# A change to a kernel

A Trainium2 kernel in raw Bass. Each change is traced through the code before it is run; then its result is given, and at the end why.

## The inputs

From the reference program:

~~~python
D_MODEL = 1024
BATCH = 1
SEQ = 2048
DEPTH = 1
CHUNK = 64
Q_BLOCK = 128
EPS = 1e-6
N_HEADS_A = 8
N_KV_A = 2
HEAD_DIM = 64
ROT_DIM = HEAD_DIM // 4
ROPE_THETA = 500000.0
N_IDX_HEADS = 8
IDX_DIM = 32
IDX_ROT_DIM = IDX_DIM // 4
TOPK_MAX = 256
WIDTH_A = N_HEADS_A * HEAD_DIM
POOL_WINDOWS = (2, 4, 8, 16)
N_POOL_GROUPS = 4
POOL_GROUP_DIM = 128
WIDTH_B = N_POOL_GROUPS * POOL_GROUP_DIM
N_BRANCHES = 2
SPLIT_SIZES = (
    WIDTH_A,
    N_KV_A * HEAD_DIM,
    N_KV_A * HEAD_DIM,
    N_IDX_HEADS * IDX_DIM,
    IDX_DIM,
    N_IDX_HEADS,
    WIDTH_A,
    WIDTH_B,
    WIDTH_B,
    N_BRANCHES * D_MODEL,
)
D_IN = int(sum(SPLIT_SIZES))
SPLIT_POINTS = [int(s) for s in np.cumsum(SPLIT_SIZES)[:-1]]
N_Q_HEADS = 8
N_KV_HEADS = 2
GQ = N_Q_HEADS // N_KV_HEADS
WINDOW = 128
BLOCK = 128
ROPE_THETA_2 = 10000.0
D_A = N_Q_HEADS * HEAD_DIM
D_KV = N_KV_HEADS * HEAD_DIM
CHUNK_2 = 128
N_GROUPS = 4
D_B = D_MODEL // 2
GROUP_W = D_B // N_GROUPS
NEG = -1e30
def setup_inputs(seed=0):
    out = dict(first_inputs(seed))
    for name, value in second_inputs(seed + 1).items():
        if name != "x":
            out[name + "_2"] = value
    return out
def setup_inputs(seed=0):
    import zlib
    import numpy as np
    out = dict(_drawn_inputs(seed))
    spreads = {}
    factors = {'norm_g': 5.422,
     'merge_bias': 8.0,
     'q_norm_g': 8.0,
     'k_norm_g': 8.0,
     'g_post_2': 33.744,
     'sinks_2': 200.0,
     'ln_v_g_2': 64.0,
     'ln_v_b_2': 200.0,
     'b_ada_2': 8.0,
     'g_pre_2': 8.0,
     'b_s_2': 33.89,
     'w_proj_a_2': 6.49}
    for name, (base, spread) in spreads.items():
        noise = np.random.default_rng([zlib.crc32(name.encode()), seed]).standard_normal(out[name].shape)
        drawn = base * np.exp(spread * noise) if base else spread * noise
        out[name] = __import__('jax').numpy.asarray(drawn.astype(out[name].dtype))
    for name, factor in factors.items():
        out[name] = (out[name] * factor).astype(out[name].dtype)
    return out
~~~

## The kernel

This version passes the check below. Parts that the changes do not touch are left out, as marked.

~~~python
from contextlib import ExitStack
import numpy as np
import concourse.bass as bass
from concourse import mybir
ALU = mybir.AluOpType
ACT = mybir.ActivationFunctionType
F32 = mybir.dt.float32
F32R = mybir.dt.float32r
BF16 = mybir.dt.bfloat16
F16 = mybir.dt.float16
I32 = mybir.dt.int32
U32 = mybir.dt.uint32
AX = mybir.AxisListType.X
DS = bass.ds
P = 128
SEQ = 2048
D = 1024
T = SEQ // P
KD = D // P
BANK = 512
GROUPS = SEQ // BANK
HD = 64
NH = 8
NKV = 2
REP = NH // NKV
# ... lines 26 to 31 left out
LOWEST = -3.0e38
# ... lines 33 to 35 left out
THIRD = 356
Q2, K2, V2, ZA2, UB2, VB2, ZB2, GA2 = 0, 512, 640, 768, 1280, 1792, 2304, 2816
WINDOWS = (2, 4, 8, 16)
HALO = 16
# ... lines 40 to 43 left out
    for theta, half in FREQS:
        out.append(np.float32(theta) ** (-np.arange(half, dtype=np.float32) / np.float32(half)))
    return [float(v) for v in np.concatenate(out)]
class Counter:
    def __init__(self, eng, sem, base=0):
        self.eng, self.sem, self.base, self.n = eng, sem, base, 0
    def __call__(self, ins):
        ins.then_inc(self.sem, 1)
        self.n += 1
        self.eng.wait_ge(self.sem, self.base + self.n)
# ... lines 54 to 76 left out
        with nc.allow_non_contiguous_dma(reason="a few KB of parameters"):
            sp.dma_start(c.gcol[:], c.norm_g.rearrange("o (k p) -> p (o k)", p=P)).then_inc(gcol_loaded, 16)
    def load_positions(sp):
        with nc.allow_non_contiguous_dma(reason="a few KB of parameters"):
# ... lines 81 to 83 left out
        with nc.allow_non_contiguous_dma(reason="a few KB of parameters"):
# ... lines 85 to 118 left out
        step = Counter(dve, dve_chain)
# ... lines 120 to 126 left out
        parts = [6.28125]
# ... lines 128 to 133 left out
        for part in parts:
# ... lines 135 to 138 left out
        step(nc.vector.scalar_tensor_tensor(out=mirrored[:], in0=ang[:], scalar=-1.0, in1=ang[:],
                                            op0=ALU.mult, op1=ALU.min))
# ... lines 141 to 159 left out
    def step(u):
        for offset, stage in stages:
            t = u - offset
            if 0 <= t < T:
                stage(t, t % 2, t // 2)
# ... lines 165 to 181 left out
def phase_tokens(c, stack, second):
    SCALE, H, PROJECT, HEADS, PACK, TURN = range(6)
    nc = c.nc
    sb, ps, sem = c.alloc(stack, "t2" if second else "t1")
# ... lines 186 to 191 left out
        width = 1280
        half = HD // 2
# ... lines 194 to 196 left out
        width = 3 * THIRD
        half = HD // 8
# ... lines 199 to 223 left out
        unread = sb("unread", [P, BANK], BF16)
# ... lines 225 to 240 left out
    w_loaded = [sem(f"w_loaded{k}") for k in range(KD)]
# ... lines 242 to 253 left out
    SEED = 2
# ... lines 255 to 662 left out
BATCHES = [((15, 11, 5), (13, 9, 7, 3)), ((14, 10, 4), (12, 8, 6, 2))]
NB = 7
NACT = 3
KEYS = 1024
def phase_first(c, stack):
    nc = c.nc
    sb, ps, sem = c.alloc(stack, "p1")
# ... lines 670 to 675 left out
    N_HALF = len(PLACES)
    N_UNITS = 2 * N_HALF
    SLOTS_W, NPR, NO = 3, 4, 4
# ... lines 679 to 681 left out
        half, at = divmod(n, N_HALF)
# ... lines 683 to 693 left out
    TILES = [list(a) + list(b) for a, b in BATCHES]
# ... lines 695 to 698 left out
    IDX_UNITS = [(0, 15), (52, 72)]
    TRY_UNITS = [(15, 52), (72, 106)]
# ... lines 701 to 707 left out
        lo, hi = IDX_UNITS[half]
        return max(0, (hi - lo) * KD * (x + 1 - FROM[half]) // (N_HEADS - FROM[half]))
    def beside_head(half, x, lag):
        lo, hi = IDX_UNITS[half]
        return [n for n in range(lo, hi) if slices(half, x - lag - 1) < (n - lo + 1) * KD <= slices(half, x - lag)]
    def beside_try(half, j):
        lo, hi = TRY_UNITS[half]
# ... lines 715 to 729 left out
    side = sb("side", [P, 2, SEQ], BF16)
# ... lines 731 to 748 left out
    w_loaded = [sem("w_even"), sem("w_odd")]
    w_hi_done, w_lo_done = sem("w_hi_done"), [sem(f"w_lo_done{n}") for n in range(SLOTS_W)]
    unit_done, evac_done, mul_done = sem("unit_done"), sem("evac_done"), sem("mul_done")
    stored = [sem(f"stored{n}") for n in range(NO)]
# ... lines 753 to 764 left out
    with nc.Block() as block:
# ... lines 766 to 848 left out
        def _(pool):
            nc.gpsimd.memset(edge[:], 0.0).then_inc(edge_zero, 1)
            pool.wait_ge(edge_zero, 1)
            nc.gpsimd.memset(edge[0:CHUNK, 2 * P - CHUNK:2 * P], NEG).then_inc(edge_ready, 1)
            for m in range(2 * CHUNKS):
                if not in_index(m):
                    pool.wait_ge(w_hi_done, m + 1)
                    for e in split_try(m):
                        if e % TRIES < TRIES - 1:
                            pool.wait_ge(cand_ready, e + 2)
                    for k in range(0, KD, 2):
                        last = nc.gpsimd.tensor_tensor(w_lo[:, m % SLOTS_W, k:k + 2], w_raw[:, m % 2, k:k + 2],
                                                       f32(w_hi[:, m % SLOTS_W, k:k + 2]), ALU.subtract)
                    last.then_inc(w_lo_done[m % SLOTS_W], 1)
# ... lines 863 to 930 left out
        def _(dve):
# ... lines 932 to 1002 left out
            def make_mask(half, b, step):
# ... lines 1004 to 1014 left out
                nc.vector.scalar_tensor_tensor(out=keep[:, 0:n], in0=ranks[:, 0:n], scalar=room[:, b:b + 1], in1=s,
                                               op0=ALU.is_le, op1=ALU.subtract).then_inc(tied, 1)
# ... lines 1017 to 1042 left out
        def _(pe):
            def products(n, k):
# ... lines 1045 to 1053 left out
                hi, lo = hT[:, 0, k, g * BANK:(g + 1) * BANK], hT[:, 1, k, g * BANK:(g + 1) * BANK]
# ... lines 1055 to 1083 left out
                for k in range(KD):
                    products(n, k)
def phase_attention(c, stack):
# ... lines 1087 to 1097 stand in the diff
    prob = sb("prob", [P, NPROB * REP, SEQ], F32)
    tops = sb("tops", [P, STATS, GROUPS], F32)
    top = sb("top", [P, STATS], F32)
    minus = sb("minus", [P, STATS], F32)
    total = sb("total", [P, STATS], F32)
    inv = sb("inv", [P, STATS], F32)
# ... lines 1104 to 1119 stand in the diff
        n = (i + 1) * P
        return [(k0, min(BANK, n - k0)) for k0 in range(0, n, BANK)]
    KEYS = [sum(i + 1 for i, _ in TURNS[:turn]) for turn in range(N_TURNS + 1)]
    PIECES = [sum(REP * len(pieces(i)) for i, _ in TURNS[:turn]) for turn in range(N_TURNS + 1)]
    TILES = [(turn, j) for turn, (i, _) in enumerate(TURNS) for j in range(i + 1)]
# ... lines 1125 to 1131 stand in the diff
            n = (i + 1) * P
            if col + n > SEQ:
                b, col = b + 1, 0
            out.append((b, col))
            col += n
        return out
    BINS = packed()
# ... lines 1139 to 1141 left out
        return KEYS[max(t for t in range(N_TURNS) if BINS[t][0] == b) + 1] if b >= 0 else 0
    def place(turn, r):
        b, col = BINS[turn]
# ... lines 1145 to 1147 left out
    def feeding():
# ... lines 1149 to 1152 left out
        for turn, (i, _) in enumerate(TURNS):
# ... lines 1154 to 1156 left out
            for x, (r, m) in enumerate(items):
# ... lines 1158 to 1164 left out
                for q in range(REP) if turn < BATCHED else [r]:
                    exps_at[min(step + 1, KEYS[turn])].append((turn, q))
                inverts_at[min(step + 2, KEYS[turn])].append((turn, r))
        return scores_at, exps_at, inverts_at
    SCORES_AT, EXPS_AT, INVERTS_AT = feeding()
# ... lines 1170 to 1177 stand in the diff
    with nc.Block() as block:
        @block.sync
        def _(sp):
            def load(i):
                s = i % NQ
                if i >= NQ:
                    sp.wait_ge(read, PIECES[2 * (i - NQ + 1)])
                sp.dma_start(f32(qT[:, s]).rearrange("p h t -> p (h t)"), c.qT[i]).then_inc(q_loaded[s], 16)
                sp.dma_start(mask[:, s, 0:(i + 1) * P], c.mask[i * P:(i + 1) * P, 0:(i + 1) * P]).then_inc(q_loaded[s], 16)
            def load_z(turn):
                i, g = TURNS[turn]
                if turn >= 2:
# ... lines 1190 to 1218 stand in the diff
        def _(pool):
            def normalise(turn, r):
                n = (TURNS[turn][0] + 1) * P
                pool.wait_ge(inv_done, negations(turn, r))
                if turn < BATCHED:
                    (at, col), st = place(turn, 0), (turn * REP) % STATS
                    p, f = prob[:, at:at + REP, col:col + n], spread(inv[:, st:st + REP], 2, n)
                else:
                    (at, col), st = place(turn, r), (turn * REP + r) % STATS
                    p, f = prob[:, at, col:col + n], inv[:, st:st + 1].to_broadcast([P, n])
                nc.gpsimd.tensor_tensor(p, p, f, ALU.mult).then_inc(normed, 1)
            for n in range(N_TILES + 1):
                for turn, r in INVERTS_AT[n]:
                    normalise(turn, r)
        @block.vector
        def _(dve):
            def scores(turn, r, m):
# ... lines 1236 to 1240 left out
                if g == 0 and r == 0 and m == 0:
                    dve.wait_ge(q_loaded[i % NQ], 32 * (i // NQ + 1))
# ... lines 1243 to 1245 left out
                nc.vector.tensor_tensor_reduce(out=prob[:, at, col + k0:col + k0 + n], in0=s_ps[unit % NS][:, 0:n],
                                               in1=mask[:, i % NQ, k0:k0 + n], scale=1.0, scalar=LOWEST, op0=ALU.add,
                                               op1=ALU.max, accum_out=tops[:, st, m:m + 1]).then_inc(read, 1)
# ... lines 1249 to 1257 left out
                nc.vector.tensor_reduce(top[:, st:st + 1], tops[:, st, 0:m + 1], AX, ALU.max).then_inc(maxed, 1)
# ... lines 1259 to 1261 left out
            def invert(turn, r):
                head = turn * REP + r
                st = head % STATS
# ... lines 1265 to 1268 left out
                lo = st - r if turn < BATCHED else st
                nc.vector.reciprocal(inv[:, lo:st + 1], total[:, lo:st + 1]).then_inc(inv_done, 1)
            def finish(turn):
                s = turn % 2
                dve.wait_ge(weighed, KEYS[turn + 1])
# ... lines 1274 to 1287 stand in the diff
        @block.scalar
        def _(act):
            def exponential(turn, r):
                n = (TURNS[turn][0] + 1) * P
                head = turn * REP + r
                st, (at, col) = head % STATS, place(turn, r)
                act.wait_ge(negated, negations(turn, r))
                if head >= STATS:
                    before, q = divmod(head - STATS, REP)
                    act.wait_ge(inv_done, negations(before, q))
                p = prob[:, at, col:col + n]
                nc.scalar.activation(p, p, ACT.Exp, bias=minus[:, st:st + 1], scale=SCALE, accum_out=total[:, st:st + 1]
                                     ).then_inc(exped, 1)
            def copy_keys(n):
                act.wait_ge(turned, n + 1)
# ... lines 1303 to 1308 stand in the diff
                copy_keys(n)
        @block.tensor
        def _(pe):
            def scores(turn, r, m):
# ... lines 1313 to 1315 left out
                if g == 0 and r == 0 and m == 0:
                    pe.wait_ge(q_loaded[i % NQ], 32 * (i // NQ + 1))
                    if i % 4 == 0:
                        pe.wait_ge(k_loaded, 16 * (i // 4 + 1))
                if unit >= NS:
                    pe.wait_ge(read, unit - NS + 1)
# ... lines 1322 to 1325 left out
            def turn_keys(n):
# ... lines 1327 to 1329 left out
                if n >= NT:
                    pe.wait_ge(copied, n - NT + 1)
                for r in range(REP):
                    at, col = place(turn, r)
                    last = nc.tensor.transpose(t_ps[n % NT][:, r, :], prob[:, at, col + j * P:col + (j + 1) * P], c.ident[:])
                last.then_inc(turned, 1)
            def weigh(n):
                turn, j = TILES[n]
                i, g = TURNS[turn]
# ... lines 1339 to 1514 stand in the diff
    wa, wb, wo = (c.w_proj_a_2, c.w_proj_b_2, c.w_out_2) if second else (c.w_branch_a, c.w_branch_b, c.w_out)
    x_dram = c.x1 if second else c.x
    out_dram = c.out[0] if second else c.x1
    KB = KD // 2
# ... lines 1519 to 1521 left out
    NO = 4
# ... lines 1523 to 1528 left out
    src = sb("src", [P, 2, BANK], F32)
# ... lines 1530 to 1541 left out
    w_loaded, w_hi_done, w_lo_done = [sem(f"w_loaded{n}") for n in range(KD)], sem("w_hi_done"), sem("w_lo_done")
    raw_loaded = [sem(f"raw_loaded{x}") for x in range(RING)]
    src_loaded, g_loaded = [sem("s_even"), sem("s_odd")], [sem("g_even"), sem("g_odd")]
# ... lines 1545 to 1549 left out
    y_hi_done, y_lo_done, produced, out_done = sem("y_hi_done"), sem("y_lo_done"), sem("produced"), sem("out_done")
    x_loaded, stored = [sem("x_even"), sem("x_odd")], [sem("st_even"), sem("st_odd")]
    squared, meaned, powered, scaled = sem("squared"), sem("meaned"), sem("powered"), sem("scaled")
    ON_DVE = range(0, KD, 2)
    def part(w, k):
# ... lines 1555 to 1557 left out
    def wait_low(eng, x):
        if x in ON_DVE:
            eng.wait_ge(lo_done[0], ON_DVE.index(x) + 1)
# ... lines 1561 to 1564 left out
    def o_ps(t):
        return b_ps[t % NO][:].rearrange("p j n -> p (j n)")
    with nc.Block() as block:
        @block.sync
        def _(sp):
            def load_src(x):
                tg, k = divmod(x, KD)
                cols = slice(tg * BANK, (tg + 1) * BANK)
# ... lines 1573 to 1575 left out
                sp.dma_start(raw(x), branch[:, cols]).then_inc(raw_loaded[x] if x < RING else src_loaded[x % 2], 16)
            def load_weights(n):
                for half, w in enumerate((wa, wb)):
                    sp.dma_start(part(w_raw, n)[:, half * KB:(half + 1) * KB],
                                 w[0, :, n * P:(n + 1) * P].rearrange("(k p) n -> p k n", p=P)).then_inc(w_loaded[n], 16)
            def load_gates(u):
# ... lines 1582 to 1584 left out
                sp.dma_start(gates[:, u % 2], c.gT.rearrange("(b d) p t -> d p b t", b=2)[dc, :, :, tg * BANK:(tg + 1) * BANK]
                             ).then_inc(g_loaded[u % 2], 16)
# ... lines 1587 to 1622 left out
        def _(pool):
            def low(t):
                pool.wait_ge(y_hi_done, t + 1)
                nc.gpsimd.tensor_tensor(y_lo[:, t % 2], tile(t), f32(y_hi[:, t % 2]), ALU.subtract).then_inc(y_lo_done, 1)
            for x in range(GROUPS * KD):
                if x not in ON_DVE:
                    pool.wait_ge(hi_done, x + 1)
                    nc.gpsimd.tensor_tensor(in_lo[:, x % RING], raw(x), f32(in_hi[:, x % RING]), ALU.subtract
                                            ).then_inc(lo_done[1], 1)
            low(0)
            low(1)
            for k in range(1, KD - 1, 2):
                pool.wait_ge(wo_hi_done, k + 1)
                nc.gpsimd.tensor_tensor(part(w_lo, k), part(w_raw, k), f32(part(w_hi, k)), ALU.subtract
                                        ).then_inc(wo_lo_done[k], 1)
            for t in range(T):
                if t >= 1 and t + 1 < T:
                    low(t + 1)
                if second:
                    s = t % 2
                    pool.wait_ge(squared, t + 1)
                    nc.gpsimd.tensor_tensor(stat[:, s, 1:2], stat[:, s, 0:1], c.eps[:, 0:1], ALU.add).then_inc(meaned, 1)
                    pool.wait_ge(meaned, t + 1)
                    nc.gpsimd.tensor_tensor(stat[:, s, 2:3], stat[:, s, 1:2], c.minus_half[:, 0:1], ALU.pow).then_inc(powered, 1)
# ... lines 1647 to 1776 left out
def phase_second(c, stack):
    nc = c.nc
    sb, ps, sem = c.alloc(stack, "p2")
# ... lines 1780 to 1782 left out
    COLUMN = {"z": ZA2, "u": UB2, "b": ZB2, "g": GA2}
# ... lines 1784 to 1787 left out
    N_HALF = len(PLACES)
    N_UNITS = 2 * N_HALF
    SLOTS_W, NPR, NO = 3, 3, 4
    def unit_of(n):
        half, at = divmod(n, N_HALF)
# ... lines 1793 to 1803 left out
    PAIRS = REP // 2
    WIN = 2 * P
    TURNS = [(i, g) for i in range(T) for g in range(NKV)]
# ... lines 1807 to 1809 left out
    NT = 4
# ... lines 1811 to 1813 left out
        return sum(len(key_tiles(i)) for i, _ in TURNS[:turn])
    def turn_at(n, first):
        half, at = divmod(n, N_HALF)
# ... lines 1817 to 1837 left out
    pt = sb("pt", [P, NT, REP, P], F32)
    z = sb("z", [P, 2, PAIRS, P], F32)
    aT = sb("aT", [P, 2, PAIRS, P], F32)
# ... lines 1841 to 1843 left out
    o_ps = ps("o_ps", [P, PAIRS * P])
    h_loaded = [[sem(f"h_loaded{g}{k}") for k in range(KD)] for g in range(UNITS)]
    w_loaded = [sem("w_even"), sem("w_odd")]
# ... lines 1847 to 1849 left out
    stored = [sem(f"stored{n}") for n in range(NO)]
    sv_loaded = [sem("sv_even"), sem("sv_odd")]
    tile_loaded, z_loaded = [sem("tile_even"), sem("tile_odd")], [sem("zl_even"), sem("zl_odd")]
# ... lines 1853 to 1855 left out
    turned, copied, weighed, gated = sem("turned"), sem("copied"), sem("weighed"), sem("gated")
# ... lines 1857 to 1863 left out
    with nc.Block() as block:
# ... lines 1865 to 1889 left out
            def load_z(turn):
                i, g = TURNS[turn]
                for k in (2 * g, 2 * g + 1):
                    n = (i // 8) * N_HALF + PLACES.index((k, (i % 8) // 4))
                    slot, used = out_slot(n)
                    sp.wait_ge(stored[slot], 16 * (used + 1))
                if turn >= 2:
                    sp.wait_ge(gated, turn - 1)
                sp.dma_start(z[:, turn % 2], c.zuT[2 * g:2 * g + 2, :, i * P:(i + 1) * P].rearrange("c p t -> p c t")
                             ).then_inc(z_loaded[turn % 2], 16)
# ... lines 1900 to 1966 left out
        def _(pool):
            def split(m):
                pool.wait_ge(w_hi_done, m + 1)
                nc.gpsimd.tensor_tensor(w_lo[:, m % SLOTS_W], w_raw[:, m % 2], f32(w_hi[:, m % SLOTS_W]), ALU.subtract
                                        ).then_inc(w_lo_done, 1)
            def normalise(turn):
                s, lo = turn % 2, 0 if TURNS[turn][0] else P
                pool.wait_ge(inv_done, turn + 1)
                nc.gpsimd.tensor_tensor(prob[:, s, :, lo:], prob[:, s, :, lo:], spread(inv[:, s], 2, WIN - lo), ALU.mult
                                        ).then_inc(normed, 1)
            for n in range(N_UNITS):
                for m in split_at(n):
                    split(m)
                turn = turn_at(n, SCORES_AT)
                if turn is not None:
                    normalise(turn)
# ... lines 1983 to 2051 left out
            def finish(turn):
                s = turn % 2
                dve.wait_ge(weighed, keys_before(turn + 1))
                dve.wait_ge(z_loaded[s], 16 * (turn // 2 + 1))
                if turn >= 2:
                    dve.wait_ge(a_stored[s], 16 * (turn // 2))
                nc.vector.tensor_tensor(aT[:, s].rearrange("p c t -> p (c t)"), o_ps[:], z[:, s].rearrange("p c t -> p (c t)"),
                                        ALU.mult).then_inc(gated, 1)
# ... lines 2060 to 2084 left out
        def _(pe):
            def products(n):
# ... lines 2087 to 2092 left out
                for k in range(KD):
                    if place == 0:
                        pe.wait_ge(h_loaded[g][k], 16 * (half + 1))
                    hi, lo = hT[:, 0, k, g * BANK:(g + 1) * BANK], hT[:, 1, k, g * BANK:(g + 1) * BANK]
# ... lines 2097 to 2101 left out
            def scores(turn):
                i, g = TURNS[turn]
                s, lo = i % 2, 0 if i else P
# ... lines 2105 to 2113 left out
            def turn_keys(turn):
                i, g = TURNS[turn]
                pe.wait_ge(normed, turn + 1)
                for j, kt in enumerate(key_tiles(i)):
# ... lines 2118 to 2120 left out
                    for r in range(REP):
                        col = (kt - i + 1) * P
                        last = nc.tensor.transpose(t_ps[n % 2][:, r, :], prob[:, turn % 2, r, col:col + P], c.ident[:])
                    last.then_inc(turned, 1)
            def weigh(turn):
                i, g = TURNS[turn]
                tiles = key_tiles(i)
                if turn:
                    pe.wait_ge(gated, turn)
                for j, kt in enumerate(tiles):
                    n = keys_before(turn) + j
                    pe.wait_ge(copied, n + 1)
                    at = kt - i + 1
# ... lines 2134 to 2137 left out
            for n in range(N_UNITS):
# ... lines 2139 to 2142 left out
                if turn is not None:
                    weigh(turn)
                turn = turn_at(n, SCORES_AT)
# ... lines 2146 to 2152 stand in the diff
    (c.x, c.positions, c.norm_g, c.w_in, c.merge_bias, c.q_norm_g, c.k_norm_g, c.pool_w, c.pool_scale,
     c.w_branch_a, c.w_branch_b, c.w_out, c.c_2, c.positions_2, c.w_ada_2, c.b_ada_2, c.g_pre_2, c.g_post_2,
     c.w_in_2, c.sinks_2, c.ln_v_g_2, c.ln_v_b_2, c.w_s_2, c.b_s_2, c.w_proj_a_2, c.w_proj_b_2, c.w_out_2) = ins
    def alloc(stack, prefix):
        def sb(name, shape, dt):
            return stack.enter_context(nc.sbuf_tensor(f"{prefix}_{name}", shape, dt))
        def ps(name, shape):
            return stack.enter_context(nc.psum_tensor(f"{prefix}_{name}", shape, F32))
        def sem(name):
            return nc.alloc_semaphore(f"{prefix}_{name}")
        return sb, ps, sem
    c.alloc = alloc
# ... lines 2165 to 2176 left out
    c.zuT = dram("s_zuT", [12, P, SEQ])
    c.gT = dram("s_gT", [16, P, SEQ])
    c.aT = dram("s_aT", [4, P, SEQ])
    c.bT = dram("s_bT", [4, P, SEQ])
    c.x = c.x.rearrange("o s d -> (o s) d")
    with ExitStack() as keep:
        sb, _, _ = alloc(keep, "keep")
        c.ident = sb("ident", [P, P], F32)
# ... lines 2185 to 2190 left out
        c.pscale = sb("pscale", [P, 4], F32)
# ... lines 2192 to 2196 left out
        c.rcount = sb("rcount", [P, 4, HALO], F32)
        c.ada_a = sb("ada_a", [P, KD], F32)
        c.ada_b = sb("ada_b", [P, KD], F32)
        c.gpost_gate = sb("gpost_gate", [P, D], F32)
        c.wi = sb("wi", [P, T, IH], F32)
        steps = {
# ... lines 2203 to 2209 stand in the diff
            "out2": lambda c, st: phase_output(c, st, True),
        }
        for name in PHASES:
# ... lines 2213 to 2230 left out
~~~

## The check

Each version is built for the chip and then run in the instruction-level simulator with its race detector on. The run must end, and the outputs must be finite and agree with the reference within bounds. A version can fail by a data race, a semaphore race, a deadlock, NaN or inf, wrong values, a read of memory that it has not written, or a refusal by the build. The simulator fills memory that was never written with NaN and refuses most reads of bytes that still belong to an earlier tile.

## Change 1, to the kernel above

~~~diff
--- before.py
+++ after.py
@@ -1087,11 +1087,13 @@
     nc = c.nc
     sb, ps, sem = c.alloc(stack, "a1")
     PAIRS = REP // 2
-    NS, NT, NPT, NPROB = 3, 3, 8, 3
+    NS, NT, NPT, NPROB = 3, 3, 7, 3
     STATS = 64
     BATCHED = 8
     NQ = 3
     qT = sb("qT", [P, NQ, NH, P], F32R)
+    with ExitStack() as shared:
+        w_ada = c.alloc(shared, "a1r")[0]("w_ada", [P, 2 * NKV, SEQ], F32)
     kT = sb("kT", [P, 2 * NKV, SEQ], F32R)
     v = sb("v", [P, T, NKV, HD], F32)
     mask = sb("mask", [P, NQ, SEQ], BF16)
@@ -1104,16 +1106,53 @@
     pt = sb("pt", [P, NPT, REP, P], F32)
     z = sb("z", [P, 2, PAIRS, P], F32)
     aT = sb("aT", [P, 2, PAIRS, P], F32)
+    area = sb("area", [P, 3 * (HALO + 2 * P) + 4 * P], F32)
+    w_pool = sb("w_pool", [P, len(WINDOWS), P], F32)
+    c_col = sb("c_col", [P, KD], F32)
+    c_sig = sb("c_sig", [P, KD], F32)
+    c_act = sb("c_act", [P, KD], F32)
+    bada = sb("bada", [P, 2 * KD], F32)
+    col = sb("col", [P, 2 * KD], F32)
+    gpre = sb("gpre", [P, KD], F32)
+    unread = sb("unread", [P, P], BF16)
     s_ps = [ps(f"s_ps{n}", [P, BANK]) for n in range(NS)]
     t_ps = [ps(f"t_ps{n}", [P, REP, P]) for n in range(NT)]
-    o_ps = [ps(f"o_ps{n}", [P, PAIRS * P]) for n in range(2)]
+    o_ps = ps("o_ps", [P, PAIRS * P])
+    side = ps("side", [P, 2 * P])
     k_loaded, v_loaded = sem("k_loaded"), sem("v_loaded")
     q_loaded, z_loaded = [sem(f"q_loaded{n}") for n in range(NQ)], [sem("z_even"), sem("z_odd")]
     scored, read, maxed, negated, exped = sem("scored"), sem("read"), sem("maxed"), sem("negated"), sem("exped")
     turned, copied, weighed = sem("turned"), sem("copied"), sem("weighed")
     inv_done, normed, gated = sem("inv_done"), sem("normed"), sem("gated")
     stored = [sem("st_even"), sem("st_odd")]
+    c_loaded, g_loaded, sig_done, c_ready = sem("c_loaded"), sem("g_loaded"), sem("sig_done"), sem("c_ready")
+    ada_loaded, rowed, taken, chain, combined = ([sem("ada_even"), sem("ada_odd")], sem("rowed"), sem("taken"),
+                                                 sem("chain"), sem("combined"))
+    wp_loaded, u_loaded, zp_loaded, halo = sem("wp_loaded"), sem("u_loaded"), [sem("zp_even"), sem("zp_odd")], sem("halo")
+    pooled_done, mapped, out_done, p_stored = (sem("pooled_done"), sem("mapped"), sem("out_done"),
+                                               [sem("ps_even"), sem("ps_odd")])
     SCALE = HD ** -0.5
+    WIDE = 2 * P
+    N_ADA = 3 * D // WIDE
+    N_COLS = 2 * D // WIDE
+    N_POOL = len(WINDOWS) * SEQ // WIDE
+    gate_b = area[:, 0:D]
+    u = area[:, 0:HALO + WIDE]
+    runs = [area[:, (n + 1) * (HALO + WIDE):(n + 2) * (HALO + WIDE)] for n in range(2)]
+    zp = [area[:, 3 * (HALO + WIDE) + n * WIDE:3 * (HALO + WIDE) + (n + 1) * WIDE] for n in range(2)]
+    def ada_step(n):
+        return 4 + 3 * n
+    def taken_by(n):
+        return 2 * min(n, N_COLS) + max(n - N_COLS, 0)
+    def pool_step(x):
+        return 46 + 7 * x
+    def pool_place(x):
+        g, j = divmod(x, SEQ // WIDE)
+        return g, j, slice(j * WIDE, (j + 1) * WIDE)
+    def at_step(n, step, count):
+        return [x for x in range(count) if step(x) == n]
+    def pooled_in(g):
+        return runs[WINDOWS[g].bit_length() - 1 & 1][:, HALO:]
     TURNS = [(i, g) for i in range(T) for g in range(NKV)]
     N_TURNS = len(TURNS)
     def pieces(i):
@@ -1125,7 +1164,6 @@
     N_TILES = len(TILES)
     AHEAD = 8
     LAG = 2
-    PAIRED = 12
     def packed():
         out, b, col = [], 0, 0
         for i, _ in TURNS:
@@ -1170,8 +1208,13 @@
     SCORED_FROM = [min(n for n in range(N_TILES + 1) if any(TURNS[turn][0] == i for turn, _, _ in SCORES_AT[n])) for i in range(T)]
     def weighed_at(n):
         m = n - LAG
-        size = 2 if m < PAIRED else 4
-        return list(range(m - size + 1, m + 1)) if m >= 0 and m % size == size - 1 else []
+        if not 0 <= m < N_TILES:
+            return []
+        turn, j = TILES[m]
+        tiles = TURNS[turn][0] + 1
+        parts = -(-tiles // 4)
+        ends = [tiles - b * tiles // parts - 1 for b in range(parts + 1)]
+        return list(range(m - (j - ends[ends.index(j) + 1]) + 1, m + 1)) if j in ends[:-1] else []
     def ended_at(n):
         return [TILES[m][0] for m in weighed_at(n) if TILES[m][1] == TURNS[TILES[m][0]][0]]
     STEPS = N_TILES + LAG + 1
@@ -1190,29 +1233,81 @@
                     sp.wait_ge(gated, turn - 1)
                 sp.dma_start(z[:, turn % 2], c.zuT[2 * g:2 * g + 2, :, i * P:(i + 1) * P].rearrange("c p t -> p c t")
                              ).then_inc(z_loaded[turn % 2], 16)
-            load(0)
-            loaded = NQ
-            for n in range(4):
+            def load_keys(n):
+                if n:
+                    sp.wait_ge(k_loaded, 16 * n)
+                    sp.wait_ge(v_loaded, 16 * n)
+                if n == 2:
+                    sp.wait_ge(rowed, N_ADA)
                 sp.dma_start(f32(kT[:, :, n * BANK:(n + 1) * BANK]),
                              c.kT[:, :, n * BANK:(n + 1) * BANK].rearrange("j p t -> p j t")).then_inc(k_loaded, 16)
                 sp.dma_start(v[:, 4 * n:4 * n + 4].rearrange("p t g w -> p t (g w)"),
                              c.v1[4 * n:4 * n + 4].rearrange("t p n -> p t n")).then_inc(v_loaded, 16)
-                if n == 0:
-                    load(1)
-                    load(2)
-                    load_z(0)
-                    load_z(1)
-                sp.wait_ge(k_loaded, 16 * (n + 1))
-                sp.wait_ge(v_loaded, 16 * (n + 1))
+            def load_ada(n):
+                if n >= 2:
+                    sp.wait_ge(rowed, n - 1)
+                for r in range(2):
+                    sp.dma_start(w_ada[:, 2 * (n % 2) + r, 2 * BANK:].rearrange("p (k n) -> p k n", n=WIDE),
+                                 c.w_ada_2[0, r * BANK:(r + 1) * BANK, n * WIDE:(n + 1) * WIDE].rearrange("(k p) n -> p k n", p=P)
+                                 ).then_inc(ada_loaded[n % 2], 16)
+            def load_pool(x):
+                g, j, cols = pool_place(x)
+                sp.wait_ge(halo, g + 1)
+                if x:
+                    sp.wait_ge(pooled_done, x)
+                if j:
+                    sp.dma_start(u, c.zuT[4 + g][:, j * WIDE - HALO:(j + 1) * WIDE]).then_inc(u_loaded, 16)
+                else:
+                    sp.dma_start(u[:, HALO:], c.zuT[4 + g][:, cols]).then_inc(u_loaded, 16)
+                if x >= 2:
+                    sp.wait_ge(p_stored[x % 2], 16 * (x // 2))
+                sp.dma_start(zp[x % 2], c.zuT[8 + g][:, cols]).then_inc(zp_loaded[x % 2], 16)
+            def store_pool(x):
+                g, _, cols = pool_place(x)
+                sp.wait_ge(out_done, x + 1)
+                sp.dma_start(c.bT[g][:, cols], zp[x % 2]).then_inc(p_stored[x % 2], 16)
+            def beside(n):
+                for x in at_step(n, ada_step, N_ADA):
+                    if x + 2 < N_ADA:
+                        load_ada(x + 2)
+                if n == ada_step(N_ADA) + 1:
+                    load_keys(2)
+                if n == ada_step(N_ADA) + 9:
+                    load_keys(3)
+                for x in at_step(n + 5, pool_step, N_POOL):
+                    load_pool(x)
+                for x in at_step(n - 5, pool_step, N_POOL):
+                    store_pool(x)
+            load(0)
+            loaded = NQ
+            load_keys(0)
+            load(1)
+            load(2)
+            load_z(0)
+            load_z(1)
+            with nc.allow_non_contiguous_dma(reason="a few KB of parameters"):
+                sp.dma_start(c_col[:], c.c_2.rearrange("o (k p) -> p (o k)", p=P)).then_inc(c_loaded, 16)
+                load_ada(0)
+                load_ada(1)
+                sp.dma_start(bada[:], c.b_ada_2[0:1, 0:2 * D].rearrange("o (k p) -> p (o k)", p=P)).then_inc(g_loaded, 16)
+                sp.dma_start(gpre[:], c.g_pre_2.rearrange("o (k p) -> p (o k)", p=P)).then_inc(g_loaded, 16)
+                sp.dma_start(w_pool[:], c.pool_w[0].rearrange("g c d -> c g d")).then_inc(wp_loaded, 16)
+            load_keys(1)
+            sp.dma_start(gate_b, c.b_ada_2[0:1, 2 * D:3 * D].to_broadcast([P, D])).then_inc(g_loaded, 16)
+            sp.dma_start(c.gpost_gate[:], c.g_post_2.to_broadcast([P, D])).then_inc(g_loaded, 16)
             for turn, (i, g) in enumerate(TURNS):
                 while loaded < T and SCORED_FROM[loaded] <= KEYS[turn + 1] + LAG + 8:
                     load(loaded)
                     loaded += 1
+                for n in range(KEYS[turn] + LAG + 1 if turn else 0, KEYS[turn + 1] + LAG + 1):
+                    beside(n)
                 sp.wait_ge(gated, turn + 1)
                 sp.dma_start(c.aT[2 * g:2 * g + 2, :, i * P:(i + 1) * P].rearrange("c p t -> p c t"), aT[:, turn % 2]
                              ).then_inc(stored[turn % 2], 16)
                 if turn + 2 < N_TURNS:
                     load_z(turn + 2)
+            for s in (0, 1):
+                sp.wait_ge(p_stored[s], 16 * N_POOL // 2)
             for s in (0, 1):
                 sp.wait_ge(stored[s], 16 * T)
         @block.gpsimd
@@ -1274,14 +1369,82 @@
                 dve.wait_ge(z_loaded[s], 16 * (turn // 2 + 1))
                 if turn >= 2:
                     dve.wait_ge(stored[s], 16 * (turn // 2))
-                nc.vector.tensor_tensor(aT[:, s].rearrange("p c t -> p (c t)"), o_ps[s][:], z[:, s].rearrange("p c t -> p (c t)"),
+                nc.vector.tensor_tensor(aT[:, s].rearrange("p c t -> p (c t)"), o_ps[:], z[:, s].rearrange("p c t -> p (c t)"),
                                         ALU.mult).then_inc(gated, 1)
+            step = Counter(dve, chain)
+            def take(n):
+                dve.wait_ge(rowed, n + 1)
+                if n == N_COLS:
+                    dve.wait_ge(g_loaded, 16 * 4)
+                for j in range(2 if n < N_COLS else 0):
+                    if n or j:
+                        dve.wait_ge(taken, taken_by(n) + j)
+                    nc.vector.tensor_tensor_reduce(out=unread[:], in0=side[:, j * P:(j + 1) * P], in1=c.ident[:], scale=1.0,
+                                                   scalar=0.0, op0=ALU.mult, op1=ALU.add,
+                                                   accum_out=col[:, 2 * n + j:2 * n + j + 1]).then_inc(taken, 1)
+                if n >= N_COLS:
+                    part = gate_b[:, (n - N_COLS) * WIDE:(n - N_COLS + 1) * WIDE]
+                    nc.vector.tensor_tensor(part, side[:], part, ALU.add).then_inc(taken, 1)
+            def combine():
+                dve.wait_ge(taken, taken_by(N_ADA))
+                step(nc.vector.tensor_tensor(bada[:], bada[:], col[:], ALU.add))
+                nc.vector.tensor_copy(c.ada_b[:], bada[:, 0:KD])
+                nc.vector.scalar_tensor_tensor(out=c.ada_a[:], in0=bada[:, KD:2 * KD], scalar=1.0, in1=gpre[:], op0=ALU.add,
+                                               op1=ALU.mult)
+                nc.vector.tensor_tensor(c.gpost_gate[:], c.gpost_gate[:], gate_b, ALU.mult).then_inc(combined, 1)
+            def clear_halo(g):
+                if g:
+                    dve.wait_ge(pooled_done, g * SEQ // WIDE)
+                else:
+                    dve.wait_ge(combined, 1)
+                nc.vector.memset(u[:, 0:HALO], 0.0).then_inc(halo, 1)
+            def pool(x):
+                g, j, _ = pool_place(x)
+                width = WINDOWS[g]
+                dve.wait_ge(u_loaded, 16 * (x + 1))
+                if x:
+                    dve.wait_ge(mapped, x)
+                src, span, n = u, 1, 0
+                while span < width:
+                    lo = 2 * span - 1
+                    dst = runs[n % 2]
+                    step(nc.vector.tensor_tensor(dst[:, lo:], src[:, lo:], src[:, lo - span:HALO + WIDE - span], ALU.add))
+                    src, span, n = dst, span * 2, n + 1
+                out = pooled_in(g)
+                last = nc.vector.scalar_tensor_tensor(out=out, in0=src[:, HALO:], scalar=1.0 / width, in1=u[:, HALO:],
+                                                      op0=ALU.mult, op1=ALU.subtract)
+                if j == 0:
+                    step(last)
+                    step(nc.vector.tensor_tensor(out[:, 0:width], src[:, HALO:HALO + width], c.rcount[:, g, 0:width], ALU.mult))
+                    last = nc.vector.tensor_tensor(out[:, 0:width], out[:, 0:width], u[:, HALO:HALO + width], ALU.subtract)
+                last.then_inc(pooled_done, 1)
+            def finish_pool(x):
+                g, _, _ = pool_place(x)
+                dve.wait_ge(mapped, x + 1)
+                dve.wait_ge(zp_loaded[x % 2], 16 * (x // 2 + 1))
+                nc.vector.scalar_tensor_tensor(out=zp[x % 2], in0=side[:], scalar=c.pscale[:, g:g + 1], in1=zp[x % 2],
+                                               op0=ALU.mult, op1=ALU.mult).then_inc(out_done, 1)
+            def beside(n):
+                for x in at_step(n - 1, ada_step, N_ADA):
+                    take(x)
+                if n == ada_step(N_ADA) + 2:
+                    combine()
+                    clear_halo(0)
+                for x in at_step(n, pool_step, N_POOL):
+                    pool(x)
+                    if (x + 1) % (SEQ // WIDE) == 0 and x + 1 < N_POOL:
+                        clear_halo((x + 1) // (SEQ // WIDE))
+                for x in at_step(n - 4, pool_step, N_POOL):
+                    finish_pool(x)
+            dve.wait_ge(sig_done, 1)
+            nc.vector.tensor_tensor(c_act[:], c_col[:], c_sig[:], ALU.mult).then_inc(c_ready, 1)
             for n in range(STEPS + 1):
                 if n < N_TILES:
                     for turn, r, m in SCORES_AT[n]:
                         scores(turn, r, m)
                     for turn, r in INVERTS_AT[n]:
                         invert(turn, r)
+                beside(n)
                 if n:
                     for turn in ended_at(n - 1):
                         finish(turn)
@@ -1303,6 +1466,8 @@
                 if n >= NPT:
                     act.wait_ge(weighed, n - NPT + 1)
                 nc.scalar.activation(pt[:, n % NPT], t_ps[n % NT][:], ACT.Copy).then_inc(copied, 1)
+            act.wait_ge(c_loaded, 16)
+            nc.scalar.activation(c_sig[:], c_col[:], ACT.Sigmoid).then_inc(sig_done, 1)
             for n in range(N_TILES):
                 for turn, r in EXPS_AT[n]:
                     exponential(turn, r)
@@ -1339,176 +1504,43 @@
                 pe.wait_ge(copied, n + 1)
                 if j == 0 and g == 0 and i % 4 == 0:
                     pe.wait_ge(v_loaded, 16 * (i // 4 + 1))
-                if j == 0 and turn >= 2:
-                    pe.wait_ge(gated, turn - 1)
+                if j == 0 and turn:
+                    pe.wait_ge(gated, turn)
                 for half, p in ((0, slice(0, HD)), (1, slice(HD, P))):
-                    last = nc.tensor.matmul(o_ps[turn % 2][p], v[:, j, g, :], pt[:, n % NPT, half::2, :],
+                    last = nc.tensor.matmul(o_ps[p], v[:, j, g, :], pt[:, n % NPT, half::2, :],
                                             start=(j == 0), stop=(j == i))
                 last.then_inc(weighed, 1)
+            def ada(n):
+                if n == 0:
+                    pe.wait_ge(c_ready, 1)
+                else:
+                    pe.wait_ge(taken, taken_by(n))
+                pe.wait_ge(ada_loaded[n % 2], 32 * (n // 2 + 1))
+                for k in range(KD):
+                    at = 2 * BANK + k % 4 * WIDE
+                    last = nc.tensor.matmul(side[:], c_act[:, k:k + 1].to_broadcast([P, P]),
+                                            w_ada[:, 2 * (n % 2) + k // 4, at:at + WIDE], start=(k == 0), stop=(k == KD - 1))
+                last.then_inc(rowed, 1)
+            def map_pool(x):
+                g, _, _ = pool_place(x)
+                if x == 0:
+                    pe.wait_ge(wp_loaded, 16)
+                    pe.wait_ge(taken, taken_by(N_ADA))
+                else:
+                    pe.wait_ge(out_done, x)
+                pe.wait_ge(pooled_done, x + 1)
+                nc.tensor.matmul(side[:], w_pool[:, g], pooled_in(g), start=True, stop=True).then_inc(mapped, 1)
             for n in range(STEPS):
                 if n < N_TILES:
                     for turn, r, m in SCORES_AT[n]:
                         scores(turn, r, m)
                     turn_keys(n)
+                for x in at_step(n, ada_step, N_ADA):
+                    ada(x)
+                for x in at_step(n - 2, pool_step, N_POOL):
+                    map_pool(x)
                 for m in weighed_at(n):
                     weigh(m)
-def phase_pool(c, stack):
-    nc = c.nc
-    sb, ps, sem = c.alloc(stack, "pl")
-    G = len(WINDOWS)
-    N_ADA = 3 * D // BANK
-    NW = 5
-    u = sb("u", [P, G, HALO + SEQ], F32)
-    z = sb("z", [P, G, SEQ], F32)
-    run = sb("run", [P, 2, HALO + SEQ], F32)
-    pooled = sb("pooled", [P, SEQ], F32)
-    w = sb("w", [P, G, P], F32)
-    wada = sb("wada", [P, NW, KD, BANK], F32)
-    c_col = sb("c_col", [P, KD], F32)
-    c_sig = sb("c_sig", [P, KD], F32)
-    c_act = sb("c_act", [P, KD], F32)
-    bada = sb("bada", [P, 2 * KD], F32)
-    col = sb("col", [P, 2 * KD], F32)
-    unread = sb("unread", [P, P], BF16)
-    gpre = sb("gpre", [P, KD], F32)
-    m_ps = ps("m_ps", [P, SEQ])
-    row = [ps(f"row{n}", [P, BANK]) for n in range(4)]
-    c_loaded, w_loaded, halo = sem("c_loaded"), sem("w_loaded"), sem("halo")
-    u_loaded, z_loaded = [sem(f"u_loaded{g}") for g in range(G)], [sem(f"z_loaded{g}") for g in range(G)]
-    ada_loaded = [sem(f"ada_loaded{n}") for n in range(N_ADA)]
-    sig_done, c_ready, rowed, taken = sem("sig_done"), sem("c_ready"), sem("rowed"), sem("taken")
-    chain, pooled_done, mapped, out_done, stored = (sem("chain"), sem("pooled_done"), sem("mapped"), sem("out_done"),
-                                                    sem("stored"))
-    GATE = 4
-    with nc.Block() as block:
-        @block.sync
-        def _(sp):
-            def load_ada(n):
-                if n >= NW:
-                    sp.wait_ge(rowed, n - NW + 1)
-                sp.dma_start(wada[:, n % NW], c.w_ada_2[0, :, n * BANK:(n + 1) * BANK].rearrange("(k p) n -> p k n", p=P)
-                             ).then_inc(ada_loaded[n], 16)
-            def load_u(g):
-                sp.dma_start(u[:, g, HALO:], c.zuT[4 + g]).then_inc(u_loaded[g], 16)
-            def load_z(g):
-                sp.dma_start(z[:, g], c.zuT[8 + g]).then_inc(z_loaded[g], 16)
-            load_u(0)
-            with nc.allow_non_contiguous_dma(reason="a few KB of parameters"):
-                sp.dma_start(w[:], c.pool_w[0].rearrange("g c d -> c g d")).then_inc(w_loaded, 16)
-                sp.dma_start(c_col[:], c.c_2.rearrange("o (k p) -> p (o k)", p=P)).then_inc(c_loaded, 16)
-                sp.dma_start(bada[:], c.b_ada_2[0:1, 0:2 * D].rearrange("o (k p) -> p (o k)", p=P)).then_inc(c_loaded, 16)
-                sp.dma_start(gpre[:], c.g_pre_2.rearrange("o (k p) -> p (o k)", p=P)).then_inc(c_loaded, 16)
-            load_ada(0)
-            load_u(1)
-            load_z(0)
-            load_ada(1)
-            load_u(2)
-            load_z(1)
-            load_ada(2)
-            load_u(3)
-            load_z(2)
-            load_z(3)
-            for n in range(3, N_ADA):
-                load_ada(n)
-            for g in range(G):
-                sp.wait_ge(out_done, g + 1)
-                sp.dma_start(c.bT[g], z[:, g]).then_inc(stored, 16)
-                if g == 1:
-                    gate_b, g_post = u[:, 0, 0:D], u[:, 0, D:2 * D]
-                    sp.dma_start(gate_b, c.b_ada_2[0:1, 2 * D:3 * D].to_broadcast([P, D])).then_inc(c_loaded, 16)
-                    sp.dma_start(g_post, c.g_post_2.to_broadcast([P, D])).then_inc(c_loaded, 16)
-            sp.wait_ge(stored, 16 * G)
-        @block.gpsimd
-        def _(pool):
-            nc.gpsimd.memset(u[:, :, 0:HALO], 0.0).then_inc(halo, 1)
-        @block.scalar
-        def _(act):
-            act.wait_ge(c_loaded, 16 * 3)
-            nc.scalar.activation(c_sig[:], c_col[:], ACT.Sigmoid).then_inc(sig_done, 1)
-        @block.vector
-        def _(dve):
-            step = Counter(dve, chain)
-            def pool_group(g):
-                width = WINDOWS[g]
-                if g == 0:
-                    dve.wait_ge(halo, 1)
-                dve.wait_ge(u_loaded[g], 16)
-                src, span, n = u[:, g], 1, 0
-                while span < width:
-                    lo = 2 * span - 1
-                    dst = run[:, n % 2]
-                    step(nc.vector.tensor_tensor(dst[:, lo:], src[:, lo:], src[:, lo - span:HALO + SEQ - span], ALU.add))
-                    src, span, n = dst, span * 2, n + 1
-                if g:
-                    dve.wait_ge(mapped, g)
-                step(nc.vector.scalar_tensor_tensor(out=pooled[:], in0=src[:, HALO:], scalar=1.0 / width, in1=u[:, g, HALO:],
-                                                    op0=ALU.mult, op1=ALU.subtract))
-                step(nc.vector.tensor_tensor(pooled[:, 0:width], src[:, HALO:HALO + width], c.rcount[:, g, 0:width], ALU.mult))
-                nc.vector.tensor_tensor(pooled[:, 0:width], pooled[:, 0:width], u[:, g, HALO:HALO + width], ALU.subtract
-                                        ).then_inc(pooled_done, 1)
-            def finish(g):
-                dve.wait_ge(mapped, g + 1)
-                dve.wait_ge(z_loaded[g], 16)
-                nc.vector.scalar_tensor_tensor(out=z[:, g], in0=m_ps[:], scalar=c.pscale[:, g:g + 1], in1=z[:, g],
-                                               op0=ALU.mult, op1=ALU.mult).then_inc(out_done, 1)
-            def columns(n):
-                dve.wait_ge(rowed, n + 1)
-                for j in range(4):
-                    if n or j:
-                        dve.wait_ge(taken, 4 * n + j)
-                    nc.vector.tensor_tensor_reduce(out=unread[:], in0=row[n % 4][:, j * P:(j + 1) * P], in1=c.ident[:], scale=1.0,
-                                                   scalar=0.0, op0=ALU.mult, op1=ALU.add,
-                                                   accum_out=col[:, 4 * n + j:4 * n + j + 1]).then_inc(taken, 1)
-            for g in range(G):
-                pool_group(g)
-                if g == 0:
-                    dve.wait_ge(sig_done, 1)
-                    nc.vector.tensor_tensor(c_act[:], c_col[:], c_sig[:], ALU.mult).then_inc(c_ready, 1)
-                else:
-                    finish(g - 1)
-                    columns(g - 1)
-            finish(G - 1)
-            columns(G - 1)
-            gate_b, g_post = u[:, 0, 0:D], u[:, 0, D:2 * D]
-            dve.wait_ge(taken, 4 * GATE)
-            step(nc.vector.tensor_tensor(bada[:], bada[:], col[:], ALU.add))
-            nc.vector.tensor_copy(c.ada_b[:], bada[:, 0:KD])
-            nc.vector.scalar_tensor_tensor(out=c.ada_a[:], in0=bada[:, KD:2 * KD], scalar=1.0, in1=gpre[:], op0=ALU.add, op1=ALU.mult)
-            dve.wait_ge(rowed, N_ADA)
-            dve.wait_ge(c_loaded, 16 * 5)
-            for n in range(2):
-                part = slice(n * BANK, (n + 1) * BANK)
-                last = nc.vector.tensor_tensor(gate_b[:, part], row[(GATE + n) % 4][:], gate_b[:, part], ALU.add)
-            step(last)
-            nc.vector.tensor_tensor(c.gpost_gate[:], g_post, gate_b, ALU.mult)
-        @block.tensor
-        def _(pe):
-            def ada(n):
-                pe.wait_ge(ada_loaded[n], 16)
-                if n >= 4:
-                    pe.wait_ge(taken, 4 * (n - 3))
-                for k in range(KD):
-                    last = nc.tensor.matmul(row[n % 4][:], c_act[:, k:k + 1].to_broadcast([P, P]), wada[:, n % NW, k, :],
-                                            start=(k == 0), stop=(k == KD - 1))
-                last.then_inc(rowed, 1)
-            def pool_map(g):
-                pe.wait_ge(pooled_done, g + 1)
-                if g:
-                    pe.wait_ge(out_done, g)
-                for j in range(GROUPS):
-                    cols = slice(j * BANK, (j + 1) * BANK)
-                    last = nc.tensor.matmul(m_ps[:, cols], w[:, g], pooled[:, cols], start=True, stop=True)
-                last.then_inc(mapped, 1)
-            pe.wait_ge(w_loaded, 16)
-            for g in range(G - 1):
-                pool_map(g)
-                if g == 0:
-                    pe.wait_ge(c_ready, 1)
-                ada(g)
-            ada(3)
-            pool_map(G - 1)
-            ada(4)
-            ada(5)
 def phase_output(c, stack, second):
     nc = c.nc
     sb, ps, sem = c.alloc(stack, "o2" if second else "o1")
@@ -2146,7 +2178,7 @@
                 if turn is not None:
                     scores(turn)
                 products(n)
-PHASES = ["tok1", "proj1", "att1", "pool", "out1", "tok2", "second", "out2"]
+PHASES = ["tok1", "proj1", "att1", "out1", "tok2", "second", "out2"]
 def build_program(nc, ins, out):
     c = Ctx()
     c.nc, c.out = nc, out
@@ -2203,7 +2235,6 @@
             "tok1": lambda c, st: phase_tokens(c, st, False),
             "proj1": phase_first,
             "att1": lambda c, st: phase_attention(c, st),
-            "pool": lambda c, st: phase_pool(c, st),
             "out1": lambda c, st: phase_output(c, st, False),
             "tok2": lambda c, st: phase_tokens(c, st, True),
             "second": phase_second,
~~~

### Trace

1. The diff, in order.
- Buffers: NPT 8→7; w_ada, opened and closed in its own stack just before kT; area, w_pool, small columns, unread.
- PSUM: two o_ps become one, plus `side`.
- Semaphores for parameters, ada, pool; step formulas; views gate_b, u, runs, zp over area.
- weighed_at: blocks of at most four tiles inside one turn; PAIRED gone.
- SP: load_keys, load_ada, load_pool, store_pool, beside.
- DVE: take, combine, clear_halo, pool, finish_pool.
- ACT: a sigmoid. PE: weigh waits `gated, turn`; ada, map_pool.
- phase_pool and its PHASES entry removed.

2. Constants. N_ADA = 3072/256 = 12, N_COLS = 8, N_POOL = 32. ada steps run 4..37; ada_step(12) = 40. pool steps run 46..263. N_TILES = 272, STEPS = 275. SP reaches beside(274), DVE 275; the last store is at 268. Nothing falls off the end.

3. Do w_ada and kT collide? Both are [P, 4, 2048] of 4 bytes, and w_ada is released before kT is taken, so they are meant to share bytes. load_ada writes `2 * BANK:` only, columns 1024..2047. load_keys(0) and (1) fill 0..1023. load_keys(2) has `sp.wait_ge(rowed, N_ADA)`, so all ada matmuls have finished; load_keys(3) follows it on SP. Slots: load_ada(2) waits rowed 1, the end of ada(0), which used rows 0 and 1. PE waits 32*(n//2+1): both 16s of each load, one pair in flight per semaphore. Layout: 4 blocks of 256 fill 1024, and PE reads row k//4, offset k%4*256. The overlay is ordered, given that the allocator hands back the freed range.

4. Can late keys starve PE? Tile i=8 needs chunk 2. Packing gives bins: turns 0-6, 7-9, 10-11, 12-13, 14-15, 16. Turn 16 is bin 5, reusing bin 2, released at KEYS[12] = 42, so its scores come around step 42 or later. SP issues load_keys(2) at beside(41), needing rowed 12 (PE step 37) and gated through turn 10 (DVE step 38). Chunk 3 at 49 precedes i=12 widely. No cycle.

5. SP blocking. beside(41) waits halo 1, produced at DVE step 42; DVE gets there using work already issued. load_pool(x) at 41+7x waits pooled_done x, from DVE step 39+7x, and p_stored from store x-2, issued at 37+7x. store_pool(x) at 51+7x waits out_done from DVE 50+7x. The `gated` waits passed before beside(n) concern finishes at steps below n. load(i) waits for reads of tile i-3, which come by KEYS of that tile; pool or take could first block DVE at about KEYS[turn]+8, later than that. feeding() is partly left out, but scores must precede KEYS[turn]. No cycle appears.

6. PE against finish, with one o_ps. weigh(j=0) of a turn is at the earliest at PE step KEYS[turn]+2 and waits gated(turn), done at DVE step KEYS[turn]+2. Before it DVE runs scores of that step (PE issued these earlier in the step), take (ada of the previous step) and finish_pool (map two steps back). All precede. The start matmul then overwrites o_ps only after DVE read it.

7. weighed_at and NPT 7. For 5 tiles, parts 2, ends [4, 2, -1]: j=2 gives tiles 0-2, j=4 gives 3-4. For 16: ends 15, 11, 7, 3. For 1: [0, -1]. Every tile occurs once. At step n PE has weighed at least n-5 tiles. It waits copied up to n-1, and copy(n-2) needs weighed n-8. Seven slots suffice.

8. Do o_ps and side share a bank? Each is 1 KiB, and the Trainium skill's PSUM page states that a starting matmul clears bits over a whole bank and that two engines in one bank and quadrant collide. Sharing would break weigh's sum across ada. The old pair had DVE reading one o_ps while PE wrote the other; three s_ps plus three t_ps plus two made eight banks, and o_ps is cut to one exactly as side appears. That fits bank-sized allocation; the allocator itself is not printed. Some risk stays.

9. ada and take. taken: two per n below 8, one after; taken_by(8) = 16, (12) = 20. ada(n) waits taken_by(n) before restarting side. In take, `wait_ge(taken, taken_by(n) + j)` orders unread's rewrites. Gate parts wait g_loaded 64, the total of bada, gpre, gate_b and gpost, so no partial meeting. c_act follows sig_done, itself after c_loaded; ada(0) follows c_ready.

10. combine waits taken 20; bada's sum is stepped before its readers; gpost_gate and gate_b both arrived under 64. The area is reused: gate_b covers 0..1023, over u, runs and part of zp[0] (816..1071). clear_halo(0) waits combined, and SP's load_pool(0) waits halo. The overlay closes there.

11. pool arithmetic. Window 2: one add into runs[0], output runs[1] (bit_length 2, minus 1, &1 = 1). Window 4: source runs[1], output runs[0]. Window 16: fourth add has lo=15, reading from column 7, valid since the third pass began there; source runs[1], output runs[0]. No column is read unwritten. For j>0 the DMA brings columns j*256-16 onward, 272 wide. Adds are stepped; the first overwrites runs only after `wait_ge(mapped, x)`. The j=0 head has each write but the last stepped. DVE's own memset of the halo is ordered before pool through halo, SP and u_loaded.

12. map and finish. map_pool(x) waits out_done x, so side is free; x=0 waits taken 20. finish_pool has one PSUM input, side, with zp in SBUF. zp slots wait p_stored 16*(x//2). Final waits are 256 per slot, 16 stores each, so bT has landed. pscale and rcount come from earlier hidden lines; the removed phase loaded neither.

13. Space: the phase's buffers come to about 188 KiB per partition, against about 208 usable; the kept tensors are partly unseen, the printed large ones a little over 5 KiB. Net growth is under 6 KiB. Names: `col` is rebound only inside nested functions, so take sees the buffer.

14. Weighing. No fault was traced. The riskiest access is load_keys(2) writing over w_ada's bytes, closed by `sp.wait_ge(rowed, N_ADA)`; next the o_ps/side bank and the hidden score feeding. The forecast is a pass.

Verdict before the run: it passes the check (chance of passing: 83 in 100).

### Result

The version passed the check.

## Why change 1 passed

A near version failed with a data race:

~~~text
PsumBankConflict: PSUM bank conflict (core 0): DVE READ(a1_o_ps) and the earlier PE WRITE(a1_o_ps) both use PSUM bank 6, partitions 0-31, and nothing orders them: the earlier instruction is PE instruction #4667 and engine DVE is only synchronized with PE instructions through #4666.
Prior Instruction I-13139 :  PE Matmult wait:S[a1_copied]>=2 out=[dt.float32@a1_o_ps_set+256:[[512, 64], [1, 256]]] in=[dt.float32@a1_pt_set+512:[[3584, 128], [256, 2], [1, 128]], dt.float32@a1_v_set+64:[[2048, 128], [1, 64]]] start_tensor_calc=True stop_tensor_calc=True tile_size=(128, 64) tile_position=(0, 0) 
[cut]
~~~

From that version to this one (the hunks that bear on the fault; 7 others are left out):

~~~diff
--- before.py
+++ after.py
@@ -1118,6 +1118,6 @@
     s_ps = [ps(f"s_ps{n}", [P, BANK]) for n in range(NS)]
     t_ps = [ps(f"t_ps{n}", [P, REP, P]) for n in range(NT)]
-    o_ps = ps("o_ps", [P, 2, PAIRS * P])
-    side = ps("side", [P, 2, 2 * P])
+    o_ps = ps("o_ps", [P, PAIRS * P])
+    side = ps("side", [P, 2 * P])
     k_loaded, v_loaded = sem("k_loaded"), sem("v_loaded")
     q_loaded, z_loaded = [sem(f"q_loaded{n}") for n in range(NQ)], [sem("z_even"), sem("z_odd")]
@@ -1366,5 +1370,5 @@
                 if turn >= 2:
                     dve.wait_ge(stored[s], 16 * (turn // 2))
-                nc.vector.tensor_tensor(aT[:, s].rearrange("p c t -> p (c t)"), o_ps[:, s], z[:, s].rearrange("p c t -> p (c t)"),
+                nc.vector.tensor_tensor(aT[:, s].rearrange("p c t -> p (c t)"), o_ps[:], z[:, s].rearrange("p c t -> p (c t)"),
                                         ALU.mult).then_inc(gated, 1)
             step = Counter(dve, chain)
@@ -1501,8 +1505,8 @@
                 if j == 0 and g == 0 and i % 4 == 0:
                     pe.wait_ge(v_loaded, 16 * (i // 4 + 1))
-                if j == 0 and turn >= 2:
-                    pe.wait_ge(gated, turn - 1)
+                if j == 0 and turn:
+                    pe.wait_ge(gated, turn)
                 for half, p in ((0, slice(0, HD)), (1, slice(HD, P))):
-                    last = nc.tensor.matmul(o_ps[p, turn % 2], v[:, j, g, :], pt[:, n % NPT, half::2, :],
+                    last = nc.tensor.matmul(o_ps[p], v[:, j, g, :], pt[:, n % NPT, half::2, :],
                                             start=(j == 0), stop=(j == i))
                 last.then_inc(weighed, 1)
~~~

The place most easily broken is the single accumulator `o_ps`: DVE reads it in `finish` while PE goes on to the next turn. `if j == 0 and turn:` with `pe.wait_ge(gated, turn)` stops the first matmul of every turn after turn 0 until DVE has finished reading the turn before.

The near version shows what that prevents. It declared `o_ps` as `[P, 2, PAIRS * P]`: 512 fp32, 2 KiB, one bank holding both turn parities. PE waited only for `gated, turn - 1` and only from turn 2, so turn 1 waited for no read of `o_ps` at all. The message fits: the write goes to `a1_o_ps_set+256` in rows of 512, with `v_set+64` and `copied>=2`, which is turn 1 (i=0, g=1) in the second half. DVE, likely in `finish(0)`, is synchronized only through #4666, likely turn 0's last matmul.

The rule comes from the message and from the Trainium skill's PSUM page: engines must be kept apart by bank and 32-partition quadrant, not by address. Disjoint halves of a bank therefore do not help. The passing kernel before the change had two separate `o_ps` tensors, which protected the looser wait.

`side` became a single buffer too, with `pe.wait_ge(taken, taken_by(n))` and `pe.wait_ge(out_done, x)`. The near version declared it with two slots, but the fault it printed is in `o_ps`, so what that form of `side` would do is not shown.

On a chip. No chip run of this version is shown, and a pass in the simulator leaves that open.

The trace in hindsight. Step 6 decides it: the next turn's start matmul overwrites `o_ps` only after DVE has read it. Recounted, the previous turn's finish is at DVE step KEYS[turn]+2 and the first weigh at PE step KEYS[turn]+2 at the earliest, so the full wait adds no cycle. 

Step 8 left open whether `o_ps` shares a bank with `side`; the near message puts `o_ps` in bank 6, which fits three `s_ps` and three `t_ps` ahead of it, with `side` likely in bank 7. In that version each of the two fills a bank, so the message does not settle where the 1 KiB tensors lie; the pass speaks for them. The final step ranked the key overlay above this wait, though the near version failed at `o_ps`.

Steps 4 and 5 leaned on the partly left-out `feeding`, step 3 on the allocator reusing freed bytes, and step 13 on unseen kept tensors. The pass settles these, `feeding` in the simulator only.

To carry over. When a change merges PSUM tensors or lets two turns share a bank, check that each PE write waits for the other engine's last read of that whole bank and quadrant, including the first turns that a `turn >= 2` guard skips.
